# A change to a kernel

A Trainium2 kernel in raw Bass. Each change is traced through the code before it is run; then its result is given, and at the end why.

## The inputs

From the reference program:

~~~python
D_MODEL = 1024
BATCH = 1
SEQ = 512
DEPTH = 1
D_MIX = D_MODEL
D_LRU = D_MIX // 2
D_CONV = D_MIX - D_LRU
LRU_HEADS = 8
LRU_HEAD_DIM = D_LRU // LRU_HEADS
LRU_CONV_WIDTH = 4
LRU_C = 8.0
LRU_A_MIN = 0.9
LRU_A_MAX = 0.999
CONV_GROUPS = 8
CONV_GROUP_DIM = D_CONV // CONV_GROUPS
CONF_KERNEL = 31
PEER_HEADS = 8
PEER_N_KEYS = 128
PEER_N_EXPERTS = PEER_N_KEYS ** 2
PEER_D_QUERY = 256
PEER_HALF = PEER_D_QUERY // 2
PEER_TOPK = 16
PEER_BLOCK = 128
EPS = 1e-6
DEPTH_2 = 2
N_A_LAYERS = (DEPTH_2 + 1) // 2
N_B_LAYERS = DEPTH_2 - N_A_LAYERS
HEAD_DIM = 64
N_HEADS = D_MODEL // HEAD_DIM
N_KV = 4
GQA_R = N_HEADS // N_KV
KV_DIM = N_KV * HEAD_DIM
NUM_BUCKETS = 32
MAX_DISTANCE = 2048
CMP_BLOCK = 32
CMP_STRIDE = 16
CMP_HIDDEN = 256
SEL_BLOCK = 64
SEL_TOPN = 8
SEL_Q_CHUNK = 16
FORCE_BONUS = 100.0
WIN = 256
BAND_BLOCK = 128
DILATIONS = ((128, 1), (512, 4), (2048, 16))
N_DIL = len(DILATIONS)
FFN_HIDDEN = -(-8 * D_MODEL // (3 * 256)) * 256
RMS_EPS = 1e-6
def setup_inputs(seed=0):
    out = dict(first_inputs(seed))
    for name, value in second_inputs(seed + 1).items():
        if name != "x":
            out[name + "_2"] = value
    return out
def setup_inputs(seed=0):
    import zlib
    import numpy as np
    out = dict(_drawn_inputs(seed))
    spreads = {}
    factors = {'lru_b_rg': 6.112,
     'lru_b_ig': 5.395,
     'beta_lru': 2.999,
     'beta_conv': 2.772,
     'a_b_gate_2': 3.275,
     'a_pe_k_2': 8.0,
     'kv_norm_2': 4.103}
    for name, (base, spread) in spreads.items():
        noise = np.random.default_rng([zlib.crc32(name.encode()), seed]).standard_normal(out[name].shape)
        drawn = base * np.exp(spread * noise) if base else spread * noise
        out[name] = __import__('jax').numpy.asarray(drawn.astype(out[name].dtype))
    for name, factor in factors.items():
        out[name] = (out[name] * factor).astype(out[name].dtype)
    return out
~~~

## The kernel

This version passes the check below. Parts that the changes do not touch are left out, as marked.

~~~python
from contextlib import ExitStack
import numpy as np
import concourse.bass as bass
from concourse import mybir
P = 128
ALU = mybir.AluOpType
ACT = mybir.ActivationFunctionType
F32 = mybir.dt.float32
F32R = mybir.dt.float32r
I32 = mybir.dt.int32
U32 = mybir.dt.uint32
AX_X = mybir.AxisListType.X
T = 512
TT = T // P
D = 1024
# ... lines 16 to 20 left out
PH, NKEY, TOPK = 8, 128, 16
SLOTS = PH * TOPK
HP = 2 * PH
NH, DH, NKV = 16, 64, 4
GR = NH // NKV
FK = 2816 // P
NBUCKET = 32
NCMP = (T - 32) // 16 + 1
CMP_POS = 32
# ... lines 30 to 59 left out
FIRST_UNIT, FIRST_TILE = {}, {}
# ... lines 61 to 65 left out
ARENA = 32000
# ... lines 67 to 70 left out
IN_ORDER = (8, 9, 10, 11, 14, 15, 18, 19, 12, 13, 16, 17) + tuple(range(8))
IN_UNITS = len(IN_ORDER)
DIAGS = 4
POOL_TAPS = (15, 15, 12, 4)
PRODS = 4
HALF_ROWS = 2048
# ... lines 77 to 82 left out
class Steps:
    def __init__(self, eng, sem):
        self.eng, self.sem, self.base, self.k = eng, sem, 0, 0
    def do(self, ins):
        ins.then_inc(self.sem, 1)
# ... lines 88 to 98 left out
        self.before = self.s.base, self.s.k
# ... lines 100 to 107 left out
def program(nc, t):
    with ExitStack() as ctx:
        def sb(name, shape, dtype=F32):
            return ctx.enter_context(nc.sbuf_tensor(name, shape, dtype))
        def sem(name):
            return ctx.enter_context(nc.semaphore(name))
        ps = ctx.enter_context(nc.psum_tensor("ps", [P, 8, 512], F32))
# ... lines 115 to 141 left out
        class Region:
            def __init__(self, at=0):
                self.at = at
            def take(self, *shape):
                size = int(np.prod(shape))
                ap = arena[:, self.at:self.at + size]
                self.at += size
                assert self.at <= ARENA, self.at
                names = "abcd"[:len(shape)]
                if len(shape) > 1:
                    ap = ap.rearrange(f"p ({' '.join(names)}) -> p {' '.join(names)}",
                                      **dict(zip(names[:-1], shape[:-1])))
                return ap
# ... lines 155 to 181 left out
        low = e.take(4, 2 * D)
        qT = low[:, 3, :].rearrange("p (a b) -> p a b", b=T)
        q_first = low[:, 3, :].rearrange("p (a b) -> p a b", b=P)
        skT = e.take(HP, NKEY)
        s_all = e.take(TT, HP * NKEY)
# ... lines 187 to 189 left out
        uvrow = [(low[:, 0, :], low[:, 1, :]), (low[:, 2, :], mid[:, 0, :]), (mid[:, 1, :], mid[:, 2, :]),
                 (mid[:, 3, :], mid[:, 4, :]), (skT.rearrange("p a b -> p (a b)"), low[:, 3, :]),
# ... lines 192 to 197 left out
        hot = arena[:, e.at - 2 * TOPK * TOPK:e.at].rearrange("p (a b c) -> p a b c", a=2, b=TOPK)
# ... lines 199 to 206 left out
        proj = a.take(20, T)
        vtok = a.take(2, TT, 256)
        hg = a.take(2, 2, 2, 2 * NCMP)
        kcmp = a.take(2, NCMP)
        vcmp = a.take(256)
        gateA = a.take(TT, 3 * NH)
# ... lines 213 to 219 stand in the diff
        in_early = [early.take(T - P) for _ in range(15)]
        in_early += [Region(ARENA - (T - P)).take(T - P)] + [ring[:, j, D:D + T - P] for j in range(RING)]
# ... lines 222 to 232 stand in the diff
        attn = sq
        f = Region()
        scaled, silu, gated = f.take(2, T), f.take(2, T), f.take(2, T)
        sums_f = arena[:, 0:3 * T].rearrange("p (a b) -> p a b", a=3)
        sums_a = sq[:, 2:6, :]
        def rounded(name, at, *shape):
            assert at % 32 == 0
            return nc.alloc_sbuf_tensor_at(name, [P, *shape], F32R, offset=at)
        n_hi, n_lo = rounded("n_hi", n_at, DK, T), rounded("n_lo", sq_at, DK, T)
        at = [arena_at + 4 * f.at + 4 * x for x in (0, FK * T)] + [arena_at + 4 * (ARENA - 11 * P * x) for x in (4, 2)]
        assert f.at + 2 * FK * T <= ARENA - 4 * 11 * P and a.at <= ARENA - 4 * 11 * P
        hid_hi, hid_lo = rounded("hid_hi", at[0], FK, T), rounded("hid_lo", at[1], FK, T)
        w_hi, w_lo = rounded("w_hi", at[2], 2, 11 * P), rounded("w_lo", at[3], 2, 11 * P)
        b = Region()
        qB, kvB, vtokB = b.take(24, T), b.take(12, T), b.take(3, TT, 256)
        ptB = b.take(2, 20 * P)
        pB = Pieces([b.take(2 * 1280), b.take(2 * 1280), kvB.rearrange("p a b -> p (a b)")[:, 6 * T:6 * T + 2 * 1280]])
        mxB, denB, invB = b.take(3, 2, 4), b.take(3, 2), b.take(3, 2)
        tabB = n[:, :, :].rearrange("p a b -> p (a b)").rearrange("p (x y d) -> p x y d", x=2, y=2)
        tabB0 = [x[:, :].rearrange("p (y d) -> p y d", y=2) for x in (std, rstd)]
        x_in = [sem(f"x_in{j}") for j in range(TT)]
        vec_in, const_in, gw_in, onehot_in, rel_in = (sem(x) for x in (
            "vec_in", "const_in", "gw_in", "onehot_in", "rel_in"))
        mix_ready, row_squared, row_added = sem("mix_ready"), sem("row_squared"), sem("row_added")
        prod_ready, pool_added, asq_ready, ix_ready, gelu_ready = (sem(x) for x in (
            "prod_ready", "pool_added", "asq_ready", "ix_ready", "gelu_ready"))
        y_squared, conv_added, yb_ready, lru_added, yl_ready = (sem(x) for x in (
            "y_squared", "conv_added", "yb_ready", "lru_added", "yl_ready"))
        out_added, ffn_ready, tok_scaled = sem("out_added"), sem("ffn_ready"), sem("tok_scaled")
# ... lines 262 to 264 left out
        tile_drained = sem("tile_drained")
# ... lines 266 to 274 left out
        rel_neg, row_ready, row_copied, rows_stored = sem("rel_neg"), sem("row_ready"), sem("row_copied"), sem("rows_stored")
# ... lines 276 to 318 left out
        def act_stage(act, name, feed=(), first=None, drain=None, unroll=False):
            _, units, kt = next(s for s in STREAM if s[0] == name)
            u0, rounds = FIRST_UNIT[name], units // RING
            def hi(i, no):
# ... lines 323 to 325 left out
                act.copy(w_hi[:, j % 2, 0:kt * P], ring[:, j, 0:kt * P]).then_inc(split_hi, 1)
# ... lines 327 to 360 left out
        def add_square(dve, name, k):
# ... lines 362 to 364 left out
            dve.tensor_tensor(sums_f[:, 0, :], sums_f[:, 0, :], sums_f[:, 1 + k % 2, :], ALU.add).then_inc(square_added, 1)
# ... lines 366 to 368 left out
        def take_root(act, name):
            act.wait_ge(mean_done, MEANS[name])
            act.activation(std[:, :], bank(4), ACT.Sqrt, bias=eps).then_inc(root_done, 1)
# ... lines 372 to 411 left out
        def add_residual(dve, name, ks=range(DK)):
            kt = next(s for s in STREAM if s[0] == name)[2]
            per, tiles = (2, 2) if kt == 11 else (1, RING)
            for k in ks:
                unit_full(dve, name, k // tiles, per * (k % tiles) + per - 1)
                dve.tensor_tensor(hs[k], bank(k % tiles), hs[k], ALU.add).then_inc(tile_drained, 1)
# ... lines 418 to 449 left out
        AU, AO = FIRST_UNIT["a_in"], FIRST_TILE["a_in"]
# ... lines 451 to 488 left out
        def peer_pe(pe):
# ... lines 490 to 518 left out
            def rest_scores(hd):
                pe.wait_ge(tile_drained, REST_O + 2 * hd + 2)
                pe.wait_ge(scores_drained, PH + 2 * hd)
                for tiles in ((1, 2), (3,)):
                    for tt in tiles:
                        for x in range(2):
                            at = 256 * (tt - tiles[0]) + P * x
# ... lines 526 to 566 left out
            def turn_sum(tt):
                for q in range(2):
# ... lines 569 to 571 left out
                    for j in range(4):
                        tr = pe.transpose(ps[:, 5 + q, P * j:P * j + P], acc[q][:, P * j:P * j + P], ident)
                    tr.then_inc(acc_turned, 1)
            def bias_row(c):
                if c == 0:
                    pe.wait_ge(rel_in, 16)
                    pe.wait_ge(rel_neg, 1)
                pe.wait_ge(onehot_in, 16 * (c // 4 + 1))
                if c >= 2:
# ... lines 581 to 587 stand in the diff
                    pe.wait_ge(w_landed[p % RING], 16 * ((AU + p) // RING + 1))
                if p == 0:
                    pe.wait_ge(in_ready, k + 1)
                mm = pe.matmul(ps[:, p % 2, 0:EARLY], ring[:, p % RING, k * P:(k + 1) * P], n[:, k, 0:EARLY],
# ... lines 592 to 630 left out
        def early_add(dve, x):
# ... lines 632 to 638 left out
            dve.tensor_tensor(total, total, sums_a[:, 2 + which, 0:EARLY], ALU.add).then_inc(square_added, 1)
        def peer_act(act):
# ... lines 641 to 650 left out
            def token_root():
                act.wait_ge(mean_done, MEANS["tok"])
                act.activation(tok_std[:, :], ps[:, 1, 0:TT], ACT.Sqrt, bias=eps).then_inc(root_done, 1)
            def keep_first_query(hd):
                act.wait_ge(unit_done, QU + 2 * hd + 2)
                act.copy(q_first[:, 2 * hd:2 * hd + 2, :].rearrange("p a b -> p (a b)"),
                         ps[:, 2 + hd % 2, 0:2 * P]).then_inc(tile_drained, 2)
            def keep_first_scores(hd):
                act.wait_ge(scores_full, hd + 1)
                act.copy(s_all[:, 0, 256 * hd:256 * hd + 256], ps[:, 4 + hd % 2, 0:256]).then_inc(scores_drained, 1)
            def keep_rest_query(u):
                act.wait_ge(unit_done, REST_U + u + 1)
                act.wait_ge(scores_full, PH + 2 * max(0, u // 2 - 1))
                act.copy(qT[:, u % 4, 0:T - P], ps[:, 2 + u % 2, 0:T - P]).then_inc(tile_drained, 1)
            def keep_rest_scores(hd):
                act.wait_ge(scores_full, PH + 2 * hd + 1)
                act.copy(s_all[:, 1:3, 256 * hd:256 * hd + 256],
                         bank(4).rearrange("p (a b) -> p a b", a=2)).then_inc(scores_drained, 1)
                act.wait_ge(scores_full, PH + 2 * hd + 2)
                act.copy(s_all[:, 3, 256 * hd:256 * hd + 256], ps[:, 5, 0:256]).then_inc(scores_drained, 1)
            def keep_tokens():
                for q in range(2 * TT):
                    act.wait_ge(tok_turned, q + 1)
                    act.copy(ntok[:, q // 2, 512 * (q % 2):512 * (q % 2) + 512], bank(6 + q % 2)).then_inc(tok_copied, 1)
# ... lines 675 to 687 left out
            def gelu(no):
                p = pair_of(no)
                act.wait_ge(dots_ready, no + 1)
                tt = no // TILE_GROUPS
                act.activation(gel[:, p, :], dots[:, p, :], ACT.Gelu_apprx_tanh,
# ... lines 693 to 708 stand in the diff
                    if tt:
                        act.wait_ge(acc_turned, 2 * tt)
                    act.copy(acc[q], bank(2 * (tt % 2) + q)).then_inc(acc_ready, 1)
            def early_rhs(k):
                act.wait_ge(peer_added, 2 * (TT - 1))
                act.wait_ge(uv_used, last_use[5] + 1)
                act.activation(n[:, k, 0:EARLY], h[:, k, 0:EARLY], ACT.Copy,
# ... lines 716 to 721 stand in the diff
                hd, g = divmod(no, GROUPS)
                if no in (4, 6):
                    keep_first_scores(HEADS_FIRST + no // 2 - 2)
# ... lines 725 to 744 left out
        def retrieve(dve, step, tt, i):
# ... lines 746 to 796 left out
            dve.scalar_tensor_tensor(out=expert_id[:, tt, TOPK * i:TOPK * i + TOPK],
                                     in0=pick[:, 0, :], scalar=float(NKEY), in1=pick[:, 1, :],
                                     op0=ALU.mult, op1=ALU.add).then_inc(ids_ready, 1)
# ... lines 800 to 810 left out
        def dot_products(dve, no):
            (tt, _), p = place_of(no), pair_of(no)
            dve.wait_ge(uv_landed[p], 16 * PAIR * landings[no][1])
            for r in range(PAIR):
                u = uvrow[p][r][:, 0:D]
                ins = dve.tensor_tensor_reduce(out=u, in0=u, in1=ntok[:, tt, :], scale=1.0, scalar=0.0, op0=ALU.mult,
                                               op1=ALU.add, accum_out=dots[:, p, r:r + 1])
            ins.then_inc(dots_ready, 1)
        def weights(dve, no):
# ... lines 820 to 823 left out
            for r in range(PAIR):
                ins = dve.tensor_scalar(diag[:, no % DIAGS, r, :], ident, gel[:, p, r:r + 1], gate[:, tt, slot + r:slot + r + 1],
                                        ALU.mult, ALU.mult)
            ins.then_inc(diag_ready, 1)
        def peer_dve(dve, step):
# ... lines 829 to 834 left out
            def add_sum(tt):
                for q in range(2):
                    dve.wait_ge(acc_turned, 2 * tt + q + 1)
                    part = h[:, 4 * q:4 * q + 4, P * tt:P * tt + P]
                    dve.tensor_tensor(part, ps[:, 5 + q, :].rearrange("p (a b) -> p a b", a=4), part,
                                      ALU.add).then_inc(peer_added, 1)
            for no in range(ALL_GROUPS):
# ... lines 842 to 850 left out
                if no == LATE_GROUPS:
                    dve.memset(relb[NBUCKET:NBUCKET + 1, :], NEG).then_inc(rel_neg, 1)
# ... lines 853 to 856 left out
        def peer_pool(pool):
            pool.wait_ge(ylru_ready, LK)
            pool.dma_start(skT, t["sub_keys"]).then_inc(sk_in, 16)
# ... lines 860 to 872 left out
            for no in range(ALL_GROUPS):
                gather(no)
                if no == WG_AT:
                    pool.dma_start(wg, t["a_gate"]).then_inc(wg_in, 16)
                    pool.dma_start(pe2, t["pe"]).then_inc(pe_in, 16)
                    pool.dma_start(w2, t["w2"]).then_inc(w2_in, 16)
                if no == WG_AT + GROUPS:
                    pool.wait_ge(wg_in, 16)
                    pool.wait_ge(in_gain_ready, 1)
                    pool.tensor_tensor(wg, wg, spread(in_gain[:, :], 3 * NH), ALU.mult).then_inc(wg_scaled, 1)
        silu_ready = {x: sem(f"silu_ready_{x}") for x in "ab"}
# ... lines 884 to 964 left out
        def branches(L, s, half):
# ... lines 966 to 968 left out
            rows, keys, cols = slice(lo, lo + 64), P * (qt + 1), slice(P * qt, P * qt + P)
            kv = slice(64 * g, 64 * g + 64)
            if L is LA:
                k0 = max(0, qt - 2)
                wide = keys - P * k0
# ... lines 974 to 982 left out
            wide = keys - P * k0
# ... lines 984 to 1068 left out
        def copy_chunk(copy, L, s, c, done):
# ... lines 1070 to 1072 left out
            if full:
                ins = copy(dst[:, 0:P * full], src[:, 0:P * full])
            if full < len(chunk):
                w = chunk[-1][1][1]
                ins = copy(dst[0:w, P * full:P * len(chunk)], src[0:w, P * full:P * len(chunk)])
            ins.then_inc(done, 1)
        def attn_dve(dve, step, L):
# ... lines 1080 to 1120 left out
            def scale(s):
                sides = [branches(L, s, half) for half in range(2)]
                dve.wait_ge(L.inv_ready, s + 1)
                if A:
                    for b in sides[0].values():
                        pr = L.p[:, s % 3, b.at:b.at + b.width]
                        ins = dve.tensor_scalar(pr, pr, L.inv[:, s % 3, 0, b.slot:b.slot + 1], None, ALU.mult)
                    b, by = sides[1]["sel"], L.inv[:, s % 3, 1, 1:2]
                else:
                    pr = L.p[:, s % 3, 0:sum(b.width for b in sides[0].values())]
                    ins = dve.tensor_scalar(pr, pr, L.inv[:, s % 3, 0:1], None, ALU.mult)
                    b, by = sides[1][2], L.inv[:, s % 3, 1:2]
                ins.then_inc(L.scaled, 1)
# ... lines 1134 to 1143 left out
        def attn_act(act, L):
            A = L is LA
            def exponentials(s):
# ... lines 1147 to 1151 left out
                for half in range(2):
                    if not A:
                        n_all = sum(b.width for b in sides[half].values())
                        pr = L.p[:, s % 3, 1280 * half:1280 * half + n_all]
                        ins = act.activation(pr, pr, ACT.Exp, bias=L.mx[:, s % 3, half, 3:4], scale=-1.0,
# ... lines 1157 to 1159 left out
                    for b in sides[half].values():
                        pr = L.p[:, s % 3, b.at:b.at + b.width]
                        ins = act.activation(pr, pr, ACT.Exp, bias=L.mx[:, s % 3, half, b.slot:b.slot + 1], scale=-1.0,
                                             accum_out=L.den[:, s % 3, half, b.slot:b.slot + 1])
                ins.then_inc(L.exp_done, 1)
# ... lines 1165 to 1181 left out
        def attn_pool(pool, L):
            for s in range(STEPS):
                pool.wait_ge(L.inv_ready, s + 1)
                side = branches(L, s, 1)
                if L is LA:
                    for b in (side["win"], side["cmp"]):
                        pr = L.p[:, s % 3, b.at:b.at + b.width]
                        ins = pool.tensor_scalar(pr, pr, L.inv[:, s % 3, 1, b.slot:b.slot + 1], None, ALU.mult)
                else:
                    pr = L.p[:, s % 3, 1280:1280 + side[0].width + side[1].width]
                    ins = pool.tensor_scalar(pr, pr, L.inv[:, s % 3, 1:2], None, ALU.mult)
                ins.then_inc(L.scaled_rest, 1)
        def attn_tables(sp, L):
# ... lines 1195 to 1197 left out
            for it in range(8):
                head, x = heads(it)[0], it % 2
                if it >= 2:
                    sp.wait_ge(L.bank_read, PER * TT * (it - 1))
                if L is LA:
                    sp.dma_start(tabA[:, x, :, 0:512], toeplitz(head, "sel", 512)).then_inc(L.tab_in[x], 16)
                    sp.dma_start(tabA[:, x, :, 512:896], toeplitz(head, "win", 384)).then_inc(L.tab_in[x], 16)
                else:
                    sp.dma_start(tabB0[x], toeplitz(head, "dil0", 256)).then_inc(L.tab_in[x], 16)
                    sp.dma_start(tabB[:, x, :, 0:512], toeplitz(head, "dil1", 512)).then_inc(L.tab_in[x], 16)
                    sp.dma_start(tabB[:, x, :, 512:1024], toeplitz(head, "dil2", 512)).then_inc(L.tab_in[x], 16)
        wg_in, w1_in, w2_in, pe_in, tcmp_in = (sem(x) for x in ("wg_in", "w1_in", "w2_in", "pe_in", "tcmp_in"))
        gl_ready, gl_biased, gate_ready, vt_turned, vt_copied, cin_ready, hc_ready, hg_ready, cmp_ready, cmp_copied = (
# ... lines 1211 to 1216 stand in the diff
                if q >= 2:
                    pe.wait_ge(copied, q - 1)
                for j in range(4):
                    tt, gp = 2 * tp + j // 2, j % 2
                    tr = pe.transpose(ps[:, banks[q % 2], P * j:P * j + P], src[:, first[x] + gp, P * tt:P * tt + P], ident)
# ... lines 1222 to 1238 left out
                for j in range(RING):
                    drain_unit(dve, name, dst, i, j, scale)
        IN_BANKS = (0, 1, 2, 3, 6)
# ... lines 1242 to 1249 stand in the diff
            pe.wait_ge(in_ready, DK + 1)
            pe.wait_ge(tile_drained, AO + IN_UNITS)
            for p in range(IN_UNITS):
                pe.wait_ge(w_landed[p % RING], 16 * ((AU + IN_UNITS + p) // RING + 1))
                for k in range(DK):
# ... lines 1255 to 1261 stand in the diff
            pe.wait_ge(tile_drained, AO + IN_UNITS + 1)
            for tt in range(TT):
                tr = pe.transpose(ps[:, 5, P * tt:P * tt + P], rstd[:, P * tt:P * tt + P], ident)
# ... lines 1265 to 1271 stand in the diff
                                       cin[:, kv, p, :], start=p == 0,
                                       stop=p == CMP_POS // 2 - 1)
                    mm.then_inc(hc_ready, 1)
            pe.wait_ge(tile_drained, AO + IN_UNITS + 12)
            turn_values(pe, proj, (14, 18), 2, vt_turned, vt_copied, (1, 2))
            pe.wait_ge(gl_biased, 1)
            pe.wait_ge(w2_in, 16)
            pe.wait_ge(hg_ready, 4)
            for half in range(2):
                for tile in range(2):
                    pe.matmul(ps[64 * half:64 * half + 64, 4, 0:62], w2[:, 0, tile, :], hg[:, 0, tile, half, :],
                              start=tile == 0, stop=tile == 1)
            for g in range(NKV):
                u, half = divmod(g, 2)
                for tile in range(2):
                    mm = pe.matmul(ps[0:NCMP, 5, 64 * g:64 * g + 64], hg[:, 1, tile, half, NCMP * u:NCMP * u + NCMP],
# ... lines 1288 to 1291 left out
            pe.matmul(ps[:, 7, 0:TT * 48], flip, gateA.rearrange("p a b -> p (a b)"), start=True,
                      stop=True).then_inc(gate_flipped, 1)
            pe.wait_ge(cmp_copied, 2)
            pe.wait_ge(tile_drained, AO + 2 * IN_UNITS)
# ... lines 1296 to 1298 left out
        def layer_a_act(act):
            act.wait_ge(square_added, 2 * DK - 2)
            act.wait_ge(peer_added, 2 * TT)
            act.activation(sums_a[:, 2:4, :].rearrange("p a b -> p (a b)").rearrange("p (k t) -> p k t", k=DK),
                           h[:, :, EARLY:T], ACT.Square).then_inc(square_ready, 1)
            act.wait_ge(mean_done, MEANS["a_mix"])
# ... lines 1305 to 1318 stand in the diff
            attn_act(act, LA)
        def layer_a_dve(dve, step):
            dve.wait_ge(peer_added, 2 * TT)
# ... lines 1322 to 1324 left out
            step.do(dve.tensor_reduce(sums_a[:, 0, EARLY:T], last.rearrange("p k t -> p t k"), AX_X, ALU.add))
# ... lines 1326 to 1328 left out
            dve.tensor_reduce(sums_a[:, 1, EARLY:T], last.rearrange("p k t -> p t k"), AX_X, ALU.add).then_inc(square_added, 1)
# ... lines 1330 to 1342 left out
            dve.wait_ge(rows_stored, 32)
            dve.wait_ge(tile_drained, AO + IN_UNITS)
            def drain_in(p):
                u = IN_ORDER[p]
                for cols, src in ((slice(0, EARLY), in_early[p]), (slice(EARLY, T), last_columns(p))):
                    to, by = proj[:, u, cols], rstd[:, cols]
                    if src is not in_early[p]:
                        dve.wait_ge(unit_done, AU + IN_UNITS + 4 * (p // 4) + 4)
                    if u < 8:
                        to = to.rearrange("p (a t) -> p a t", t=P)
                        src, by = (x.rearrange("p (a t) -> p a t", t=P)[:, :, ::-1] for x in (src, by))
                        ins = dve.scalar_tensor_tensor(out=to, in0=src, scalar=-DH ** -0.5, in1=by, op0=ALU.mult, op1=ALU.mult)
# ... lines 1355 to 1374 stand in the diff
                step.do(dve.scalar_tensor_tensor(out=hs[k], in0=hs[k], scalar=col("fin1_g", k), in1=first_rstd,
                                                 op0=ALU.mult, op1=ALU.mult))
            step.settle()
            dve.wait_ge(turned_rstd, 1)
            step.do(dve.tensor_copy(rstd_tok[:, :], ps[:, 5, 0:T:P]))
            step.settle()
            dve.wait_ge(gb_in, 16)
            for tt in range(TT):
                ins = dve.scalar_tensor_tensor(out=gateA[:, tt, :], in0=ps[:, 7, 48 * tt:48 * tt + 48],
                                               scalar=rstd_tok[:, tt:tt + 1], in1=gate_bias[:, :], op0=ALU.mult, op1=ALU.add)
            ins.then_inc(gl_biased, 1)
            copy_values(dve, vtok, 2, vt_turned, vt_copied, (1, 2))
            dve.wait_ge(gate_flipped, 1)
            step.do(dve.tensor_copy(gateA.rearrange("p a b -> p (a b)"), ps[:, 7, 0:TT * 48]))
# ... lines 1389 to 1395 left out
        def layer_a_sp(sp):
            sp.wait_ge(rows_stored, 32)
            for x in range(8):
                src = bass.AP(tensor=rows_dram.tensor, offset=ROW_AT["cmp"] + x,
                              ap=[[CMP_LEN, 16], [ROWLEN, NH], [1, CMP_COLS]])
                sp.dma_start(tcmp[16 * x:16 * x + 16, :, :], src).then_inc(tcmp_in, 16)
            sp.wait_ge(tile_drained, AO + 2 * IN_UNITS)
# ... lines 1403 to 1413 left out
            pe.wait_ge(tile_drained, FIRST_TILE["kv"] + 12)
# ... lines 1415 to 1432 left out
        def layer_b_dve(dve, step):
# ... lines 1434 to 1448 left out
            for j in range(RING):
                drain_unit(dve, "b_q", qB, 0, j, -DH ** -0.5)
            copy_values(dve, vtokB, 3, vt_turned_b, vt_copied_b)
            drain_units(dve, "b_q", qB, 1, 6, -DH ** -0.5)
# ... lines 1453 to 1458 left out
        def layer_b_sp(sp):
            sp.wait_ge(tile_drained, FIRST_TILE["b_down"] - 2 * FK - DK)
            attn_tables(sp, LB)
        @block.sync
        def _(sp):
            def load_x(k):
                sp.dma_start(h[:, 2 * k:2 * k + 2, :], t["x"][:, 2 * k:2 * k + 2, :]).then_inc(x_in[k], 16)
            for name, units, kt in STREAM:
                u0 = FIRST_UNIT[name]
                if name == "a_out":
                    layer_a_sp(sp)
                if name == "b_out":
                    layer_b_sp(sp)
                if name == "a_in":
# ... lines 1473 to 1482 stand in the diff
                    if not first:
                        sp.wait_ge(unit_done, u0 + past + RING * i + j - RING + 1)
                    sp.dma_start(ring[:, j, 0:kt * P],
                                 t[name][bass.ds(RING * i + j, 1)].rearrange("u p c -> p (u c)")).then_inc(w_landed[j], 16)
                if u0 == 0:
# ... lines 1488 to 1491 left out
                    sp.dma_start(consts[:, :], t["consts"]).then_inc(const_in, 16)
                    load(0, 2, True)
                    load(0, 3, True)
                if name == "w_out":
                    for j in range(RING):
                        load(0, j, False)
                    for j in range(RING):
                        sp.wait_ge(half_done, j + 1)
                        load(1, j, True)
                    continue
                if name in ("w_q", "a_in"):
                    for part in range(2):
                        with sp.Fori(0, units // 2 // RING) as i:
# ... lines 1505 to 1507 left out
                with sp.Fori(1 if u0 == 0 else 0, units // RING) as i:
                    for j in range(RING):
                        load(i, j, False)
            for k in range(0, DK, 2):
                sp.wait_ge(n_ready, k + 1)
                sp.dma_start(t["out"][:, k:k + 1, :], n[:, k:k + 1, :]).then_inc(out_done, 16)
            sp.wait_ge(out_done, 16 * DK)
        @block.tensor
        def _(pe):
# ... lines 1517 to 1535 left out
            def lru_gates():
                pe.wait_ge(gw_in, 32)
# ... lines 1538 to 1546 left out
            pe.wait_ge(const_in, 16)
# ... lines 1548 to 1570 left out
            def out_half(u, x):
# ... lines 1572 to 1574 left out
                for k in range(LK):
                    if u == 0:
                        pe.wait_ge((yb_ready, yl_ready)[x], k + 1)
                    at = (LK * (u % 2) + k) * P
# ... lines 1579 to 1606 left out
        def _(act):
            act.dma_start(vec[:, :], t["vec"]).then_inc(vec_in, 16)
# ... lines 1609 to 1615 left out
            act.wait_ge(const_in, 16)
            act.wait_ge(mean_done, MEANS["mix"])
            act.activation(std[:, :], bank(4), ACT.Sqrt, bias=eps).then_inc(root_done, 1)
# ... lines 1619 to 1635 left out
            def group_root(c):
                act.wait_ge(var_ready, c + 1)
                act.activation(group_std(c), group_var(c), ACT.Sqrt, bias=eps).then_inc(cstd_ready, 1)
            def conv_out(c):
                act.wait_ge(cn_ready, c + 1)
                act.activation(cacc[:, c, :], cacc[:, c, :], ACT.Silu, scale=col("conf_g", c),
                               bias=col("conf_nb", c)).then_inc(yconv_ready, 1)
# ... lines 1643 to 1646 left out
            def keep_gates(c):
                for g in range(4):
                    act.wait_ge(gates_ready, 4 * c + g + 1)
                    dst, bias = (igate, "b_ig") if g % 2 else (rgate, "b_rg")
                    act.activation(dst[:, g // 2, c, :], bank(4 + g % 2), ACT.Sigmoid,
                                   bias=col(bias, LK * (g // 2) + c)).then_inc(gates_read, 1)
            def gelu_gate(c):
                act.wait_ge(tile_drained, 12 + c + 1)
                act.activation(gelug[:, c, :], gelug[:, c, :], ACT.Gelu_apprx_tanh).then_inc(gelu_ready, 1)
            act.wait_ge(vec_in, 16)
# ... lines 1657 to 1707 left out
            act.activation(std[:, :], bank(5), ACT.Sqrt, bias=eps).then_inc(root_done, 1)
# ... lines 1709 to 1712 left out
            act.activation(lru_std, bank(7), ACT.Sqrt, bias=eps).then_inc(root_done, 1)
# ... lines 1714 to 1722 left out
        def _(dve):
# ... lines 1724 to 1731 left out
            dve.wait_ge(vec_in, 16)
# ... lines 1733 to 1737 left out
            for k in range(DK):
# ... lines 1739 to 1741 left out
                if k % 2:
                    for x in (k - 1, k):
                        if x:
# ... lines 1745 to 1747 left out
                            dve.tensor_tensor(sq[:, 0, :], sq[:, 0, :], sq[:, x, :], ALU.add).then_inc(row_added, 1)
            dve.wait_ge(lam_act, 1)
            dve.tensor_scalar(lamw[:, 2, :], lamw[:, 1, :], 1.0, None, ALU.add).then_inc(lam_dve, 1)
# ... lines 1751 to 1780 left out
            def conv_merge(c):
                dve.wait_ge(pool_added, pool_ops[c + 1])
                step.settle()
                dve.tensor_tensor(cacc[:, c, :], cacc[:, c, :], conv_part(c), ALU.add).then_inc(conv_ready, 1)
            def lru_conv(c):
                dve.wait_ge(tile_drained, 4 + c + 1)
                step.do(dve.tensor_scalar(xc[:, c, :], xpad[:, c, 0:T], col("lru_w", c), col("lru_b", c), ALU.mult, ALU.add))
                for tap in range(1, LRU_TAPS):
                    step.settle()
                    ins = dve.scalar_tensor_tensor(out=xc[:, c, :], in0=xpad[:, c, tap:tap + T], scalar=col("lru_w", LK * tap + c),
# ... lines 1791 to 1793 left out
                    else:
                        ins.then_inc(xc_ready, 1)
# ... lines 1796 to 1800 left out
            def lru_weight(d):
                dve.wait_ge(asq_ready, d + 1)
                dve.scalar_tensor_tensor(out=wrk[:, d], in0=wrk[:, d], scalar=1.0, in1=tanh_la[:, d],
                                         op0=ALU.add, op1=ALU.mult).then_inc(w_ready, 1)
# ... lines 1805 to 1833 left out
            dve.scalar_tensor_tensor(out=lamw[:, 5, :], in0=lamw[:, 3, :], scalar=-8.0, in1=lamw[:, 0, :],
                                     op0=ALU.mult, op1=ALU.add).then_inc(lam_dve, 1)
# ... lines 1836 to 1872 left out
            for c in range(1, LK):
# ... lines 1874 to 1876 left out
                dve.tensor_tensor(sq[:, LK, :], sq[:, LK, :], sq[:, LK + c, :], ALU.add).then_inc(lru_added, 1)
# ... lines 1878 to 1888 left out
            def add_ffn_square(k):
# ... lines 1890 to 1892 left out
                dve.tensor_tensor(sq[:, 0, :], sq[:, 0, :], sq[:, k, :], ALU.add).then_inc(row_added, 1)
            for k in range(DK):
# ... lines 1895 to 1897 left out
                dve.tensor_tensor(hs[k], hs[k], out_scaled[:, k % 2, :], ALU.add).then_inc(out_added, 1)
# ... lines 1899 to 1916 left out
        def _(pool):
            pool.wait_ge(gw_zero, 2)
            for half in range(2):
                pool.dma_start(gw[64 * half:64 * half + 64, :, 64 * half:64 * half + 64],
                               t["gw"][half]).then_inc(gw_in, 16)
            pool.dma_start(gate_bias[:, :], t["gate_bias"].partition_broadcast(P)).then_inc(gb_in, 16)
            def conv_adds(c):
# ... lines 1924 to 1927 left out
                for x in range(0, 4, 2):
                    first, second = prod(x), prod(x + 1)
                    pool.tensor_tensor((a, b)[x // 2], first, second, ALU.add).then_inc(pool_added, 1)
                for x in range(4, POOL_TAPS[c]):
                    y = (a, b)[x % 2]
                    pool.wait_ge(pool_added, op + x - 3)
                    pool.tensor_tensor(y, y, prod(x), ALU.add).then_inc(pool_added, 1)
                pool.wait_ge(pool_added, op + POOL_TAPS[c] - 2)
                pool.tensor_tensor(a, a, b, ALU.add).then_inc(pool_added, 1)
# ... lines 1937 to 1941 left out
            for c in range(1, LK):
# ... lines 1943 to 1945 left out
                pool.tensor_tensor(sq[:, 0, :], sq[:, 0, :], sq[:, c, :], ALU.add).then_inc(conv_added, 1)
# ... lines 1947 to 1974 left out
    for name, (top, size, allowed) in ROWS.items():
# ... lines 1976 to 1993 left out
def layout(i):
# ... lines 1995 to 1999 left out
    gw = np.stack([g["lru_w_rg"][0], g["lru_w_ig"][0]], 1).reshape(2, 2, LK, 2, 64, 64)
    gw = gw.transpose(3, 4, 0, 1, 2, 5).reshape(2, 64, 4 * LK, 64)
# ... lines 2002 to 2004 left out
    def down(w):
        return np.ascontiguousarray(np.asarray(w).reshape(2, 11, P, DK, P).transpose(3, 0, 2, 1, 4)
                                    .reshape(2 * DK, P, 11 * P))
    def out_halves(u):
        u = u.reshape(LK, 2, P, 2, LK * P)
        return np.ascontiguousarray(u.transpose(3, 0, 2, 1, 4)[::-1].reshape(DK, P, DK * P))
    qw = g["b_w_q_2"][0]
    bq = np.concatenate([paired(qw[:, d * D:(d + 1) * D], 1) for d in range(3)], 1)
    kvw = g["kv_w_2"].reshape(D, 3, 2, 256).transpose(0, 2, 1, 3).reshape(D, 1536)
    return {
        "x": np.ascontiguousarray(g["x"][0].reshape(T, DK, P).transpose(2, 1, 0)),
        "consts": constants(), "onehot": bias_onehot(), "rel_bias_2": g["rel_bias_2"],
        "vec": np.ascontiguousarray(np.concatenate([columns(v) for v in vec], 1)),
        "gw": np.ascontiguousarray(gw), "gate_bias": np.ascontiguousarray(g["a_b_gate_2"][0]),
        "w_in": units(g["w_in"][0], in_order),
        "w_out": out_halves(units(g["w_out"][0])),
        "w_q": units(g["peer_w_q"][0]),
        "sub_keys": np.ascontiguousarray(g["peer_sub_keys"][0].transpose(3, 0, 1, 2).reshape(P, HP, NKEY)),
# ... lines 2023 to 2029 stand in the diff
                                   .transpose(2, 0, 1, 3)),
        "a_out": units(paired(g["a_w_out_2"][0], 0)),
# ... lines 2032 to 2035 left out
def kernel(**inputs):
# ... lines 2037 to 2047 left out
    return np.ascontiguousarray(out.transpose(2, 1, 0)).reshape(1, T, D)
~~~

## The check

Each version is built for the chip and then run in the instruction-level simulator with its race detector on. The run must end, and the outputs must be finite and agree with the reference within bounds. A version can fail by a data race, a semaphore race, a deadlock, NaN or inf, wrong values, a read of memory that it has not written, or a refusal by the build. The simulator fills memory that was never written with NaN and refuses most reads of bytes that still belong to an earlier tile.

## Change 1, to the kernel above

~~~diff
--- before.py
+++ after.py
@@ -213,7 +213,7 @@
         after = a.at
         small = sq[:, 0:2, :].rearrange("p a b -> p (a b)")
         wg = small[:, 0:3 * NH * DK].rearrange("p (a b) -> p a b", a=DK)
-        pe2 = small[:, 384:448].rearrange("p (a b) -> p a b", a=2)
+        pe2 = small[:, 384:416].rearrange("p (a b) -> p a b", a=2)
         w2 = small[:, 448:704].rearrange("p (a b c) -> p a b c", a=2, b=2)
         relb = small[:, 704:704 + NH]
         early = Region(20 * T)
@@ -222,11 +222,13 @@
         assert e.at <= ARENA - (T - P)
         wide = Region(early.at)
         w1 = wide.take(2, CMP_POS // 2, 256)
-        cin = wide.take(2, CMP_POS // 2, NKV * NCMP)
+        cin = wide.take(2, CMP_POS // 2, NKV * NCMP + 1)
+        hid_bias = wide.take(2, 2, 1)
         a2 = Region(after)
         pA, ptA = a2.take(3, 2 * 928), a2.take(2, 16 * P)
         mxA, denA, invA = a2.take(3, 2, 3), a2.take(3, 2, 3), a2.take(3, 2, 3)
-        onehot, rowbuf = low[:, 3, :], skT.rearrange("p a b -> p (a b)")
+        onehot = [low[:, 3, :], s_all[:, 0, :]]
+        rowbuf = [skT.rearrange("p a b -> p (a b)"), s_all[:, 1, :]]
         tables = Region(ARENA - 4 * 896)
         assert max(a2.at, wide.at) <= tables.at
         tabA = tables.take(2, 2, 896)
@@ -581,7 +583,7 @@
                     pe.wait_ge(row_copied, c - 1)
                 w = min(512, ROWLEN - 512 * c)
                 pe.matmul(ps[0:NH, 4 + c % 2, 0:w], relb[0:NBUCKET + 1, :],
-                          onehot[0:NBUCKET + 1, 512 * (c % 4):512 * (c % 4) + w], start=True, stop=True).then_inc(row_ready, 1)
+                          onehot[c // 4][0:NBUCKET + 1, 512 * (c % 4):512 * (c % 4) + w], start=True, stop=True).then_inc(row_ready, 1)
             def early_in(p, k):
                 if k == 0:
                     pe.wait_ge(tile_drained, AO + p - 1)
@@ -693,16 +695,14 @@
                                scale=tok_scale[:, tt:tt + 1]).then_inc(gel_ready, 1)
             def keep_row(c):
                 act.wait_ge(row_ready, c + 1)
-                if c == 4:
-                    act.wait_ge(rows_stored, 16)
                 w, x = min(512, ROWLEN - 512 * c), c // 4
-                act.mul(rowbuf[0:NH, 512 * (c % 4):512 * (c % 4) + w], ps[0:NH, 4 + c % 2, 0:w],
+                act.mul(rowbuf[x][0:NH, 512 * (c % 4):512 * (c % 4) + w], ps[0:NH, 4 + c % 2, 0:w],
                         -1.0).then_inc(row_copied, 1)
                 if c in (3, NROWCHUNK - 1):
                     act.wait_ge(row_copied, c + 1)
                     size = min(HALF_ROWS, ROWLEN - HALF_ROWS * x)
                     act.dma_start(rows_dram[:, HALF_ROWS * x:HALF_ROWS * x + size],
-                                  rowbuf[0:NH, 0:size]).then_inc(rows_stored, 16)
+                                  rowbuf[x][0:NH, 0:size]).then_inc(rows_stored, 16)
             def keep_sum(tt):
                 for q in range(2):
                     act.wait_ge(uv_used, TILE_GROUPS * (tt + 1))
@@ -716,6 +716,8 @@
                                scale=in_gain[:, k:k + 1]).then_inc(in_ready, 1)
             def keep_early_in(p):
                 act.wait_ge(unit_done, AU + p + 1)
+                if p == 0:
+                    act.wait_ge(rows_stored, 32)
                 act.copy(in_early[p], ps[:, p % 2, 0:EARLY]).then_inc(tile_drained, 1)
             for no in range(ALL_GROUPS):
                 gelu(no)
@@ -1211,6 +1213,7 @@
             sem(x) for x in ("gl_ready", "gl_biased", "gate_ready", "vt_turned", "vt_copied", "cin_ready", "hc_ready",
                              "hg_ready", "cmp_ready", "cmp_copied"))
         vt_turned_b, vt_copied_b, gate_flipped = sem("vt_turned_b"), sem("vt_copied_b"), sem("gate_flipped")
+        bias_kept = sem("bias_kept")
         def turn_values(pe, src, first, groups, turned, copied, banks=(6, 7)):
             for q in range(2 * groups):
                 x, tp = divmod(q, 2)
@@ -1242,8 +1245,8 @@
         def last_columns(p):
             return ps[:, IN_BANKS[p // 4], P * (p % 4):P * (p % 4) + P]
         def hidden(kv, tile):
-            at = NKV * NCMP * tile
-            return ps[:, 4 * kv, at:at + NKV * NCMP]
+            at = (NKV * NCMP + 1) * tile
+            return ps[:, 4 * kv, at:at + NKV * NCMP + 1]
         def layer_a_pe(pe):
             pe.wait_ge(peer_added, 2 * TT)
             gate_logits(pe, TT - 1, range(DK)).then_inc(gl_ready, 1)
@@ -1255,7 +1258,7 @@
                     mm = pe.matmul(last_columns(p), ring[:, p % RING, k * P:(k + 1) * P], n[:, k, EARLY:T],
                                    start=k == 0, stop=k == DK - 1)
                 mm.then_inc(unit_done, 1)
-                if p == 5:
+                if p == 2:
                     pe.wait_ge(square_added, ADDS["a_ffn"])
                     for x in range(2):
                         pe.matmul(bank(4 + x), ones_d, sums_a[:, x, :], start=True, stop=True).then_inc(mean_done, 1)
@@ -1265,7 +1268,7 @@
             tr.then_inc(turned_rstd, 1)
             pe.wait_ge(w1_in, 16)
             for kv in range(2):
-                pe.wait_ge(cin_ready, kv + 1)
+                pe.wait_ge(cin_ready, kv + 2)
                 for tile in range(2):
                     for p in range(CMP_POS // 2):
                         mm = pe.matmul(hidden(kv, tile), w1[:, kv, p, P * tile:P * tile + P],
@@ -1305,14 +1308,24 @@
             act.activation(std[:, :], bank(4), ACT.Sqrt, bias=eps).then_inc(root_done, 1)
             act.wait_ge(ratio_ready, 1)
             act.activation(std[:, :], sums_a[:, 3, :], ACT.Sqrt, bias=eps).then_inc(root_done, 1)
+            for kv in range(2):
+                act.wait_ge(tile_drained, AO + IN_UNITS + 2 * kv + 2)
+                for g in range(NKV):
+                    rows, at = slice(64 * (g % 2), 64 * (g % 2) + 64), NCMP * (2 * (g % 2) + g // 2)
+                    for ab in range(2):
+                        ins = act.copy(cin[64 * ab:64 * ab + 64, kv, :, at:at + NCMP].rearrange("p c b -> p b c"),
+                                       proj[rows, 8 + 2 * kv + g // 2, 16 * ab:16 * ab + 16 * NCMP].rearrange("p (b c) -> p b c", c=16))
+                ins.then_inc(cin_ready, 1)
             act.wait_ge(gl_biased, 1)
             act.activation(gateA, gateA, ACT.Sigmoid).then_inc(gate_ready, 1)
-            act.wait_ge(tile_drained, AO + IN_UNITS + 10)
             for kv in range(2):
+                act.wait_ge(hc_ready, 2 * kv + 2)
                 for tile in range(2):
-                    act.wait_ge(hc_ready, 2 * kv + 2)
-                    act.activation(hg[:, kv, tile].rearrange("p a b -> p (a b)"), hidden(kv, tile),
-                                   ACT.Gelu_apprx_tanh).then_inc(hg_ready, 1)
+                    act.copy(hid_bias[:, kv, tile, :], hidden(kv, tile)[:, NKV * NCMP:]).then_inc(bias_kept, 1)
+                for tile in range(2):
+                    act.wait_ge(bias_kept, 2 * kv + tile + 1)
+                    act.activation(hg[:, kv, tile].rearrange("p a b -> p (a b)"), hidden(kv, tile)[:, 0:NKV * NCMP],
+                                   ACT.Gelu_apprx_tanh, bias=hid_bias[:, kv, tile, :]).then_inc(hg_ready, 1)
             act.wait_ge(cmp_ready, 1)
             act.copy(kcmp, ps[:, 4, 0:62]).then_inc(cmp_copied, 1)
             act.copy(vcmp[0:NCMP, :], ps[0:NCMP, 5, 0:256]).then_inc(cmp_copied, 1)
@@ -1355,20 +1368,9 @@
                     else:
                         ins = dve.tensor_tensor(to, src, by, ALU.mult)
                 ins.then_inc(tile_drained, 1)
-            for p in range(4):
-                drain_in(p)
             dve.wait_ge(pe_in, 16)
-            dve.wait_ge(tile_drained, AO + IN_UNITS + 4)
-            for kv in range(2):
-                for g in range(NKV):
-                    rows, at = slice(64 * (g % 2), 64 * (g % 2) + 64), NCMP * (2 * (g % 2) + g // 2)
-                    for ab in range(2):
-                        ins = dve.tensor_tensor(
-                            cin[64 * ab:64 * ab + 64, kv, :, at:at + NCMP].rearrange("p c b -> p b c"),
-                            proj[rows, 8 + 2 * kv + g // 2, 16 * ab:16 * ab + 16 * NCMP].rearrange("p (b c) -> p b c", c=16),
-                            pe2[rows, kv, 16 * ab:16 * ab + 16].unsqueeze(1).broadcast_to([64, NCMP, 16]), ALU.add)
-                ins.then_inc(cin_ready, 1)
-            for p in range(4, IN_UNITS):
+            dve.tensor_copy(cin[:, :, :, NKV * NCMP:], pe2.unsqueeze(3)).then_inc(cin_ready, 1)
+            for p in range(IN_UNITS):
                 drain_in(p)
             dve.wait_ge(gl_ready, 1)
             for k in range(DK):
@@ -1473,10 +1475,8 @@
                     sp.wait_ge(uv_used, last_use[4] + 1)
                     sp.dma_start(relb[0:NBUCKET, :], t["rel_bias_2"]).then_inc(rel_in, 16)
                     for x in range(2):
-                        if x:
-                            sp.wait_ge(row_ready, 4)
                         size = min(HALF_ROWS, ROWLEN - HALF_ROWS * x)
-                        sp.dma_start(onehot[0:NBUCKET + 1, 0:size],
+                        sp.dma_start(onehot[x][0:NBUCKET + 1, 0:size],
                                      t["onehot"][:, HALF_ROWS * x:HALF_ROWS * x + size]).then_inc(onehot_in, 16)
                     sp.wait_ge(uv_used, last_use[6] + 1)
                 def load(i, j, first, past=0):
@@ -2023,7 +2023,8 @@
         "peer_uv": np.ascontiguousarray(np.concatenate([g["peer_u"][0], g["peer_v"][0]], 1)),
         "a_in": units(np.concatenate([paired(a_in[:, :D], 1), a_in[:, D:D + 1536]], 1), IN_ORDER),
         "a_gate": np.ascontiguousarray(a_in[:, D + 1536:].reshape(DK, P, 3 * NH).transpose(1, 0, 2)),
-        "pe": np.ascontiguousarray(np.stack([np.tile(g["a_pe_k_2"][0].T, (2, 1)), np.tile(g["a_pe_v_2"][0].T, (2, 1))], 1)),
+        "pe": np.ascontiguousarray(np.stack([g["a_pe_k_2"][0], g["a_pe_v_2"][0]]).reshape(2, 2, CMP_POS // 2, DH)
+                                   .transpose(1, 3, 0, 2).reshape(P, 2, CMP_POS // 2)),
         "w1": np.ascontiguousarray(np.stack([g["a_w1_k_2"][0], g["a_w1_v_2"][0]]).reshape(2, 2, CMP_POS // 2, DH, 256)
                                    .transpose(1, 3, 0, 2, 4).reshape(P, 2, CMP_POS // 2, 256)),
         "w2": np.ascontiguousarray(np.stack([g["a_w2_k_2"][0], g["a_w2_v_2"][0]]).reshape(2, 2, P, DH)
~~~

### Trace

1. Hunks in order.
 - `pe2`: 64 columns become 32, shape [128,2,16].
 - `cin` gains a column (125); `hid_bias` [128,2,2,1] is new; `onehot` and `rowbuf` become lists whose second members are `s_all[:, 0, :]` and `s_all[:, 1, :]`.
 - `bias_row` reads `onehot[c // 4]`.
 - `keep_row` writes `rowbuf[x]` and drops its wait on `rows_stored` 16.
 - `keep_early_in(0)` waits for `rows_stored` 32.
 - `bias_kept` is new; `hidden` uses stride 125.
 - The mean matmuls move from p == 5 to p == 2; PE waits for `cin_ready` kv + 2.
 - Act fills `cin`, drops its `tile_drained` +10 wait, keeps the bias and applies it in Gelu.
 - DVE copies only `pe2` into `cin`, then drains all units.
 - SP drops its `row_ready` 4 wait between the two one-hot loads.
 - The host reshapes "pe".

2. Space. NCMP = (512 − 32)//16 + 1 = 31, so NKV*NCMP = 124. `early` ends at 10240 + 15·384 = 16000. `w1` ends at 16000 + 8192 = 24192, `cin` at 24192 + 2·16·125 = 28192, `hid_bias` at 28196. The tables start at 32000 − 3584 = 28416. The wide half of the assert therefore holds with 220 words left.

3. Is the algebra right? The host gives "pe" the shape (2·64, 2, 16), with partition 64·half + d, the same layout as "w1". `pe2.unsqueeze(3)` is [128,2,16,1], matching `cin[:, :, :, 124:]`. Column 124 of `hidden` is then w1ᵀ·pe, added as a [128,1] bias before Gelu, which equals w1ᵀ(x + pe). The tile stride of 125 keeps both tiles in 250 columns of one bank. Values agree.

4. Is `cin_ready` sound with two producers? DVE gives one after the `pe2` copy, and Act gives one per kv after `tile_drained` AO+IN_UNITS+2 and +4. DVE issues the first drain after the `pe2` copy, and the Trainium skill states that the VectorE queue is strict FIFO, so Act's increments follow that copy. Values 2 and 3 mean kv 0 and kv 1. IN_ORDER begins 8, 9, 10, 11, so +2 covers `proj` 8 and 9, and +4 covers 10 and 11.

5. Does losing Act's +10 wait expose `hg`? If the part of `a` before `proj` is empty, `hg` begins at 10240 + 2048 = 12288, on top of `in_early[5]` and `in_early[6]`. Act still waits for `gl_biased` 1 before the Gelu, and DVE issues that increment after `for p in range(IN_UNITS)` has drained everything. The retained `gl_biased` wait covers the reuse. `hid_bias` is written under `bias_kept` and read after a wait on its exact count: 1, 2, 3, 4.

6. What orders PE's `hidden(0, tile)` against the drains? It writes bank 0, columns 0 to 249. `last_columns(p)` for p = 0..3 is also bank 0, at columns 128p. Before, `cin_ready` 1 followed all four drains. Now `cin_ready` 2 needs only `tile_drained` +2, that is p = 0 and 1. DVE may still be reading p = 2 and 3 (columns 256 to 511) when PE begins bank 0. The printed waits before that matmul are `tile_drained` +1, `w1_in` and `cin_ready` 2, and none of them covers +4. The Trainium skill warns that a TensorE write and a VectorE read of one bank and quadrant collide even at disjoint columns. In practice Act's eight copies for kv 0 probably outlast two drains, so the overlap depends on the schedule. This is a real loss of ordering, though not a certain collision.

7. Mean matmuls at p == 2. They wait for `square_added`, which DVE and Act supply without any of these last units. They write banks 4 and 5 while units 0 to 2 are in bank 0. Turn sums in bank 5 were consumed before `peer_added` 2*TT, which PE has waited for. No cycle appears.

8. The new row buffers. If `e` begins at 0, `low` takes 8192, `skT` 2048, and `s_all` runs from 10240, so `s_all[:, 0:2]` overlaps the early `in_early` tiles. `keep_early_in(0)` now waits for `rows_stored` 32, and both stores follow all row copies, which follow the one-hot reads. Tiles 0 and 1 of the scores should have been consumed before the late groups that reach `last_use[4] + 1`. The order of `keep_row` and `keep_early_in` in Act's loop, and of the matching PE calls, is left out, so a deadlock there cannot be judged.

9. `rows_stored`. Two Act DMAs may now be in flight together, each adding 16. The printed waits on it are all for 32 (Act, DVE, SP), so only the complete sum satisfies them. The intermediate wait for 16 was removed in the same diff.

10. `onehot_in` has the same shape; does it keep an intermediate wait? SP now runs, for x = 0 and 1 with nothing between,
 `sp.dma_start(onehot[x][0:NBUCKET + 1, 0:size], ...).then_inc(onehot_in, 16)`.
 PE still has `pe.wait_ge(onehot_in, 16 * (c // 4 + 1))`. For c = 0..3 that is 16; from c = 4 it is 32. Previously the second load was issued only after `row_ready` 4, by which time PE had passed the wait for 16 and used the first half. Now both loads are outstanding together.

11. Run c = 0. The total can reach 32, and PE waits for 16. The Trainium skill says that a DMA on the SP queue runs on up to 16 engines finishing independently, that the sequencer posts the unused 16 − k increments at once, and that when two DMAs in flight share a semaphore, a wait for the first one's count can pass before that one has fully landed. With 33 rows, if the other side also divides by 11, k could be 11, so each load would post 5 early. Then 16 may be, for example, 5 + 5 + 6 engine completions from either load, while part of `onehot[0]` is still missing. PE would then multiply unlanded rows.

12. Does anything else hold c = 0? `rel_in` 16 and `rel_neg` 1 concern only `relb`. `row_copied` is waited for only at c ≥ 2. Being on one SP queue does not order the loads' completion, since the skill says completion is not FIFO per issuing engine. For c = 4 the wait of 32 is sound; the wait of 16 is the exposed one.

13. Weighing. Two orderings went with removed lines. The `onehot_in` wait is met first, in the retrieval phase, and its ambiguity follows from the printed code whatever the timing. The bank 0 overlap comes later. The main doubt is whether the detector treats same-queue DMA completions as ordered. The forecast is a semaphore race on `onehot_in`.

Verdict before the run: it fails with a semaphore race (chance of passing: 14 in 100).

### Result

The version failed with a semaphore race.

~~~text
SemaphoreRace: PE (I-2505) waits for semaphore $107 onehot_in >= 16, which can be met by SP (I-222) (incremented it to 16) and also by SP (I-223) (incremented it to 32): on hardware the wait may pass after either.
~~~

## Trying a fix

Steps 10 and 11 found it: I-222 and I-223 are the two `onehot_in` loads, and PE's I-2505 waits for 16, which increments of either can supply. PE needs the full 32. Step 6's lost bank 0 ordering needs a PE wait for four drains.

~~~diff
--- before.py
+++ after.py
@@ -579,5 +579,5 @@
                     pe.wait_ge(rel_in, 16)
                     pe.wait_ge(rel_neg, 1)
-                pe.wait_ge(onehot_in, 16 * (c // 4 + 1))
+                pe.wait_ge(onehot_in, 32)
                 if c >= 2:
                     pe.wait_ge(row_copied, c - 1)
@@ -1270,4 +1270,5 @@
             for kv in range(2):
                 pe.wait_ge(cin_ready, kv + 2)
+                pe.wait_ge(tile_drained, AO + IN_UNITS + 4)
                 for tile in range(2):
                     for p in range(CMP_POS // 2):
~~~

Only both loads together reach 32, and SP issues them with no PE event between, so the wait is unambiguous and adds no cycle. Of PE, the four drains need only units that it has already issued and the means already supplied at p == 2, so that wait can be met too. What remains is a fault the first message hid: the reuse of `s_all` or the left-out order of `keep_row` and `keep_early_in`. Chance of passing: 77 in 100.

The patched version passed the check.

The run confirms that the `onehot_in` race is gone; the patched version was not run on a chip. Waiting for 32 cures it but adds more order than needed: chunks 0 to 3 also wait for the second load, giving up their overlap with it. The loads stay together. The added `tile_drained` wait restores step 6's order, but no run tested it alone, so its need is not proven.

## Why change 1 failed

The deciding rule is on the Trainium skill's DMA page: two DMAs in flight sharing a semaphore can together satisfy a wait before the first has landed, which was seen as stale data on trn2. Before the change, `sp.wait_ge(row_ready, 4)` held the second load back until PE's fourth chunk was done, so the first load alone could supply the 16. The change removes that wait, while PE still waits for 16 on the shared `onehot_in`. A chip can therefore be harmed: PE may multiply one-hot rows not yet loaded (not run).

The trace in hindsight. The trace's forecast was right, and steps 10 to 12 decided it. Step 11's k = 11 was conditional on the other side of the load and is not needed. Step 8 rested partly on left-out lines and on "If `e` begins at 0"; step 5 on an assumed start of `a`. Step 8 is also wrong that both stores follow all row copies: Act issues the first store at c = 3, before the copies from c = 4 on, and only the second store follows them all. The wait for `rows_stored` 32 covers both stores, so its conclusion about that wait holds.

The result settles the doubt over same-queue completions: the checker does not order the two loads. Step 6's bank 0 overlap stays open, since the message reports only the semaphore race and the patched version adds a wait that closes the gap. Step 8's deadlock doubt falls, as the patched version passes with those lines kept.

To carry over. For each wait for a count, look at every increment of that semaphore which the wait does not count. It is safe when it is ordered after the wait, or after the increments that the wait counts. Two DMA loads issued one after the other on one queue have neither order by that alone, so when the wait between them is removed, check for a consumer that still waits for an intermediate count.
